# A change to a kernel

A Trainium2 kernel in Tile. Each change is traced through the code before it is run; then its result is given, and at the end why.

## The inputs

From the reference program:

~~~python
D_MODEL = 2048
BATCH = 1
SEQ = 256
DEPTH = 2
N_MIXERS = 2
HEAD_DIM = 128
EPS = 1e-6
FOX_HEADS = D_MODEL // HEAD_DIM
FOX_BLOCK = 128
DIL_PATTERNS = ((128, 1), (512, 4), (2048, 16))
N_GROUPS = len(DIL_PATTERNS)
DIL_SPAN = 128
DIL_HEADS = D_MODEL // (2 * HEAD_DIM)
DIL_V_DIM = D_MODEL // DIL_HEADS
ALIBI_MAX_EXP = 8.0
D_FF = 4 * D_MODEL
N_FOX_LAYERS = (DEPTH + 1) // 2
N_DIL_LAYERS = DEPTH // 2
kernel_name = "fox_dilated_hybrid_trunk"
_drawn_inputs = setup_inputs
def setup_inputs(seed: int = 0) -> dict:
    key = jax.random.key(seed)
    ks = jax.random.split(key, 16)
    D = D_MODEL
    nrm = lambda k, shape, fan_in: jax.random.normal(k, shape, jnp.float32) * fan_in ** -0.5
    x = jax.random.normal(ks[0], (BATCH, SEQ, D), jnp.float32)
    fox_qkv = nrm(ks[1], (N_FOX_LAYERS, D, 3 * FOX_HEADS * HEAD_DIM), D)
    fox_fg = 0.1 * nrm(ks[2], (N_FOX_LAYERS, D, FOX_HEADS), D)
    fox_w_in = jnp.concatenate([fox_qkv, fox_fg], axis=-1)
    fox_b_f = 3.0 + 0.1 * jax.random.normal(ks[3], (N_FOX_LAYERS, FOX_HEADS), jnp.float32)
    fox_q_gain = 1.0 + 0.02 * jax.random.normal(ks[4], (N_FOX_LAYERS, HEAD_DIM), jnp.float32)
    fox_k_gain = 1.0 + 0.02 * jax.random.normal(ks[5], (N_FOX_LAYERS, HEAD_DIM), jnp.float32)
    fox_w_out = nrm(ks[6], (N_FOX_LAYERS, FOX_HEADS * HEAD_DIM, D), FOX_HEADS * HEAD_DIM)
    dil_cols = 2 * N_GROUPS * DIL_HEADS * HEAD_DIM + DIL_HEADS * DIL_V_DIM
    dil_w_in = nrm(ks[7], (N_DIL_LAYERS, D, dil_cols), D)
    dil_q_gain = 1.0 + 0.02 * jax.random.normal(ks[8], (N_DIL_LAYERS, N_GROUPS, HEAD_DIM), jnp.float32)
    dil_k_gain = 1.0 + 0.02 * jax.random.normal(ks[9], (N_DIL_LAYERS, N_GROUPS, HEAD_DIM), jnp.float32)
    dil_w_out = nrm(ks[10], (N_DIL_LAYERS, DIL_HEADS * DIL_V_DIM, D), DIL_HEADS * DIL_V_DIM)
    mix_norm_g = 1.0 + 0.02 * jax.random.normal(ks[11], (DEPTH, D), jnp.float32)
    mlp_norm_g = 1.0 + 0.02 * jax.random.normal(ks[12], (DEPTH, D), jnp.float32)
    mlp_w_up = nrm(ks[13], (DEPTH, D, D_FF), D)
    mlp_w_down = nrm(ks[14], (DEPTH, D_FF, D), D_FF)
    return {"x": x, "fox_w_in": fox_w_in, "fox_b_f": fox_b_f, "fox_q_gain": fox_q_gain,
            "fox_k_gain": fox_k_gain, "fox_w_out": fox_w_out, "dil_w_in": dil_w_in,
            "dil_q_gain": dil_q_gain, "dil_k_gain": dil_k_gain, "dil_w_out": dil_w_out,
            "mix_norm_g": mix_norm_g, "mlp_norm_g": mlp_norm_g,
            "mlp_w_up": mlp_w_up, "mlp_w_down": mlp_w_down}
def setup_inputs(seed=0):
    import zlib
    import numpy as np
    out = dict(_drawn_inputs(seed))
    spreads = {}
    factors = {'fox_b_f': 23.272,
     'fox_q_gain': 8.0,
     'fox_k_gain': 8.0,
     'dil_q_gain': 8.0,
     'dil_k_gain': 8.0,
     'mix_norm_g': 4.687}
    for name, (base, spread) in spreads.items():
        noise = np.random.default_rng([zlib.crc32(name.encode()), seed]).standard_normal(out[name].shape)
        drawn = base * np.exp(spread * noise) if base else spread * noise
        out[name] = __import__('jax').numpy.asarray(drawn.astype(out[name].dtype))
    for name, factor in factors.items():
        out[name] = (out[name] * factor).astype(out[name].dtype)
    return out
~~~

## The kernel

This version passes the check below. Parts that the changes do not touch are left out, as marked.

~~~python
import math
from contextlib import ExitStack
import concourse.bass as bass
import concourse.tile as tile
from concourse import mybir
from concourse.masks import make_identity
from concourse._compat import with_exitstack
F32 = mybir.dt.float32
F32R = mybir.dt.float32r
I32 = mybir.dt.int32
AF = mybir.ActivationFunctionType
ALU = mybir.AluOpType
AX = mybir.AxisListType
PSUM = bass.MemoryType.PSUM
P = 128
D = 2048
S = 256
NT = S // P
NC = 512
NX = D // NC
KC = D // P
DFF = 4 * D
FH = 16
DH = 8
EPS = 1e-6
BIG = 1e30
SCALE = 128.0 ** -0.5
DILATION = (1, 4, 16)
SPAN = 128
N_SLOPES = 3 * DH
RAW_BUFS = 5
W_BUFS = 5
W_SUB = 2
RAW_SUB = 2
PARTS = ((0, 12), (12, 16))
OUT_PARTS = ((0, 12), (12, 14), (14, 16))
S_BUFS = 5
LAST_DOWN_PARTS = ((0, 8), (8, 12), (12, 16))
HC = NC // 2
PRODUCTS = (((0, 1, 5), (1, 0, 0)), ((2, 0, 1), (3, 1, 3)), ((4, 0, 2), (5, 1, 6)))
SUM_TAGS = ("kh3", "kl3", "kh4", "kl4", "kh5", "kl5", "q0", "q1", "q2", "qkw0", "qkw1", "qkw2", "pT", "t1")
WIDE = ((1, 0), (2, 0), (2, 2), (3, 0), (3, 2))
WIDE_AT = ((15, 19, 23, 27, 31, 34, 37, 39, 41, 42, 42, 43), (45, 47, 50, 53, 55, 58, 61, 63, 66, 67, 67, 68),
           (71, 74, 77, 79, 82, 85, 87, 90, 93, 93, 94, 95), (98, 101, 103, 106, 109, 111, 114, 117, 119, 119, 120, 120),
           (122, 125, 127, 130, 133, 135, 138, 141, 143, 143, 144, 145))
UP_ALONE = ((2, 3), (2, 3), (), ())
def wide_slots():
    for (b, n), at in zip(WIDE, WIDE_AT):
        for pr in range(KC // 2):
            yield at[pr], (b, n, 0, pr)
            yield at[pr], (b, n, 1, pr)
            yield at[pr] + (2 if at[pr] == WIDE_AT[0][0] else 1), (b, n, 2, pr)
        for pr in range(0, KC // 2, 2):
            yield at[KC // 2 + pr // 2], (b, n, 3, pr)
class Jobs:
    def __init__(self):
        self.now = 0
        self.live = []
        self.done = set()
        self.running = False
        self.each_step = None
    def spawn(self, gen):
        self.live.append([self.now, None, gen])
        if not self.running:
            self._run()
# ... lines 66 to 81 left out
    def tick(self):
        self.now += 1
        self._run()
        self.each_step()
    def reach(self, key):
        self.done.add(key)
        self._run()
    def need(self, key):
        tries = 0
        while key not in self.done:
            self.tick()
            tries += 1
            assert tries < 10000, key
        if tries: print('NEED', key, tries, self.now)
@with_exitstack
def trunk(ctx: ExitStack, tc, x, fox_w_in, fox_b_f, fox_q_gain, fox_k_gain, fox_w_out, dil_w_in,
          dil_q_gain, dil_k_gain, dil_w_out, mix_norm_g, mlp_norm_g, mlp_w_up, mlp_w_down, out):
    nc = tc.nc
    jobs = Jobs()
    pinned = {}
    shift = [0]
    def clear(steps):
        return steps + (jobs.now + steps + 1 + shift[0]) % 2
    def pin():
        traced = nc.cur_bb.bb.instructions
        at = len(traced)
        while at and traced[at - 1] is not pinned["last"]:
            at -= 1
        for i in traced[at:]:
            before = pinned.get(i.engine)
            if before is not None:
                tc.add_manual_dep(
# ... lines 114 to 118 left out
    const = ctx.enter_context(tc.tile_pool(name="const", bufs=1))
    act = ctx.enter_context(tc.tile_pool(name="act", bufs=1))
    wpool = ctx.enter_context(tc.tile_pool(name="wpool", bufs=1))
    work = ctx.enter_context(tc.tile_pool(name="work", bufs=1))
    small = ctx.enter_context(tc.tile_pool(name="small", bufs=8))
    dram = ctx.enter_context(tc.tile_pool(name="dram", bufs=1, space=bass.MemoryType.DRAM))
    ps_acc = ctx.enter_context(tc.tile_pool(name="ps_acc", bufs=2, space=PSUM))
    ps_tp = ctx.enter_context(tc.tile_pool(name="ps_tp", bufs=2, space=PSUM))
    ps_sc = ctx.enter_context(tc.tile_pool(name="ps_sc", bufs=2, space=PSUM))
    warm = small.tile([P, 1], F32, tag="warm", name="warm", bufs=1)
    pinned["last"] = nc.gpsimd.memset(warm, 0.0).ins
    jobs.each_step = pin
    ident = const.tile([P, P], F32, name="ident")
    make_identity(nc, ident)
    mhalf = const.tile([P, 8], F32, name="mhalf")
    nc.gpsimd.memset(mhalf, -0.5)
    spare = ps_acc.tile([P, NC], F32, tag="acc0", name="spare")
    zeros = work.tile([P, NC], F32R, tag="w", name="zeros", bufs=6)
    nc.vector.memset(zeros.bitcast(F32), 0.0)
    def wake(times):
        for _ in range(times):
            nc.tensor.matmul(spare, zeros[:, 0:P], zeros, start=True, stop=True)
    wake(7)
    gain = const.tile([P, 4 * KC + 8], F32, name="gain")
    MLP_G, FOX_G, DIL_G = 2 * KC + 8, 2 * KC, 2 * KC + 2
    def gain_rows(name, sources):
        rows = work.tile([2 * KC + 8, P], F32, tag="s", name=name, bufs=S_BUFS)
        at = 0
        for src in sources:
            nc.sync.dma_start(rows[at:at + src.shape[0], :], src)
            at += src.shape[0]
        return rows[0:at, :]
    def gain_columns(name, rows, at):
        n = rows.shape[0]
        ps = ps_tp.tile([P, 512], F32, tag="tp", name=f"ps_{name}")
        nc.tensor.transpose(ps[:, :n], rows, ident[:n, :n])
        nc.vector.tensor_copy(gain[:, at:at + n], ps[:, :n])
    per_chunk = "l (c p) -> (l c) p"
    xt = [act.tile([P, NT, NC], F32, tag=f"x{n}", name=f"x{n}") for n in range(NX)]
    xv = x[0].rearrange("(t p) d -> p t d", p=P)
    bf = const.tile([P, FH], F32, name="bf")
    wfs = work.tile([P, KC, 2 * FH], F32R, tag="t1", name="wfs")
    tables = {}
    def distances():
        di = work.tile([P, 3 * P], I32, tag="s", name="di", bufs=S_BUFS)
        nc.gpsimd.iota(di[:, 0:P], pattern=[[-1, P]], base=0, channel_multiplier=1)
        nc.gpsimd.iota(di[:, P:3 * P], pattern=[[-1, 2 * P]], base=P, channel_multiplier=1)
        return di
    def more_constants():
        yield 5
        wf = work.tile([P, KC, FH], F32, tag="t2", name="wf")
        nc.sync.dma_start(wf, fox_w_in[0][:, 3 * D:3 * D + FH].rearrange("(c p) n -> p c n", p=P))
        nc.sync.dma_start(bf, fox_b_f.to_broadcast([P, FH]))
        rows = gain_rows("g_rest", [fox_q_gain, fox_k_gain, dil_q_gain[0], dil_k_gain[0],
                                    mlp_norm_g.rearrange(per_chunk, p=P)])
        di = distances()
        yield 9
        nc.scalar.copy(wfs[:, :, 0:FH], wf)
        nc.vector.tensor_sub(wfs[:, :, FH:2 * FH], wf, wfs[:, :, 0:FH].bitcast(F32))
        jobs.done.add("wf")
        yield 1
        gain_columns("g_rest", rows, FOX_G)
        for c in (FOX_G, DIL_G, DIL_G + 1, DIL_G + 2):
            nc.vector.tensor_scalar_mul(gain[:, c:c + 1], gain[:, c:c + 1], SCALE)
        yield 1
        mask = work.tile([P, 3 * P], F32, tag="t0", name="mask")
        nc.vector.tensor_copy(mask, di)
        nc.vector.tensor_scalar(mask, mask, 0.0, None, ALU.is_ge)
        nc.vector.tensor_scalar(mask, mask, BIG, -BIG, ALU.mult, ALU.add)
        tables["mask"] = mask
        jobs.done.add("mask")
    def dilation_tables():
        yield ("n1", "halves")
        di = distances()
        yield 4
        df = work.tile([P, 3 * P], F32, tag="s", name="df", bufs=S_BUFS)
        nc.vector.tensor_copy(df, di)
        for g, r in enumerate(DILATION):
            t = work.tile([P, 3 * P], F32, tag=f"t{g}", name=f"dist{g}")
            ok = work.tile([P, 3 * P], F32, tag="s", name=f"ok{g}", bufs=S_BUFS)
            nc.vector.tensor_scalar(ok, df, 0.0, None, ALU.is_ge)
            nc.vector.tensor_scalar(t, df, float(SPAN * r), None, ALU.is_le)
            nc.vector.tensor_mul(ok, ok, t)
            yield 4
            if r > 1:
                ri = work.tile([P, 3 * P], I32, tag="s", name=f"ri{g}", bufs=S_BUFS)
                nc.vector.tensor_scalar(ri, di, r - 1, None, ALU.bitwise_and)
                nc.vector.tensor_copy(t, ri)
                nc.vector.tensor_scalar(t, t, 0.0, None, ALU.is_equal)
                nc.vector.tensor_mul(ok, ok, t)
                yield 4
            nc.vector.tensor_mul(t, df, ok)
            nc.vector.tensor_scalar(ok, ok, -BIG, BIG, ALU.mult, ALU.add)
            nc.vector.tensor_add(t, t, ok)
            tables[g] = t
            jobs.done.add(("table", g))
            yield 4
    plan = []
    units = []
    woven = {"count": 0, "due": {}, "do": None}
    def pair_of(w, r, cols):
        at, pieces = 0, []
        for c, width in cols:
            pieces.append(((slice(0, RAW_SUB), slice(at, at + width)),
                           w[r:r + RAW_SUB * P, c:c + width].rearrange("(c p) n -> p c n", p=P)))
            at += width
        return pieces
    def add(w, rows, cols):
        for r in range(rows[0], rows[1], RAW_SUB * P):
            units.append((len(plan), "rows"))
            plan.append(pair_of(w, r, cols))
            for slot in woven["due"].get(woven["count"], ()):
                add_slot(*slot)
            woven["count"] += 1
    def add_slot(w, c, what, pr):
        r = pr * RAW_SUB * P
        if what == 3:
            units.append((len(plan), "rows"))
            plan.append([((slice(0, RAW_SUB), slice(0, NC)),
                          w[r:r + 2 * RAW_SUB * P, c:c + NC].rearrange("(c q p) n -> p c q n", p=P, q=RAW_SUB)[:, :, 0])])
            return
        if what == 0:
            woven["at"] = len(plan)
            for first, by in ((0, NC), (NC, -NC)):
                corner = w[r:r + P, c + first:c + first + NC]
                rows, columns = corner.ap
                crosswise = bass.AP(corner.tensor, corner.offset, [rows, [rows[0] * P + by, RAW_SUB], columns])
                plan.append([((slice(0, RAW_SUB), slice(0, NC)), crosswise)])
        units.append((woven["at"] + 1, ("crossed", "differences", "sums")[what]))
    def add_group(*chunks, parts=PARTS):
        for a, b in parts:
            for w, cols in chunks:
                add(w, (a * P, b * P), cols)
    def add_out(w):
        add_group(*((w, [(n * NC, NC)]) for n in range(3)), parts=OUT_PARTS)
        for n in range(3, NX):
            add(w, (0, D), [(n * NC, NC)])
# ... lines 256 to 259 left out
    def add_mlp(l):
        woven["count"] = 0
        for at, (b, n, what, pr) in wide_slots():
            woven["due"].setdefault(at, []).append((mlp_w_up[l], b * D + n * NC, what, pr))
        for b in range(4):
            if b == 0:
                add_group(*((mlp_w_up[l], [(n * NC, NC)]) for n in range(2)))
            for n in UP_ALONE[b]:
                add(mlp_w_up[l], (0, D), [(b * D + n * NC, NC)])
            down = mlp_w_down[l][b * D:(b + 1) * D]
            together = 3 if b == 3 else 0
            add_group(*((down, [(n * NC, NC)]) for n in range(together)), parts=LAST_DOWN_PARTS)
            for n in range(together, NX):
                add(down, (0, D), [(n * NC, NC)])
        woven["due"] = {}
    add_mlp(0)
    for q4 in range(4):
# ... lines 277 to 284 left out
    issued = {}
    def move(dst, src):
        nc.sync.dma_start(dst, src)
    def hold(whole):
        if "paced" in issued:
            nc.gpsimd.memset(whole, 0.0)
    state = {"raw": 0, "split": 0, "done": 0}
    raws, splits = [], []
    def load():
        i = state["raw"]
        if i >= len(plan):
            return
        t = wpool.tile([P, RAW_SUB, NC], F32, tag="raw", name=f"raw{i}", bufs=RAW_BUFS)
        for (k, columns), src in plan[i]:
            hold(t)
            for rows in [slice(x, x + 1) for x in range(RAW_SUB)] if i == 1 else [None]:
                nc.sync.dma_start(t[:, k if rows is None else rows, columns], src if rows is None else src[:, rows])
        raws.append(t)
        state["raw"] += 1
    def split(parts=(slice(0, W_SUB),)):
        i = state["split"]
        if i >= len(units):
            return
        hi = wpool.tile([P, W_SUB, NC], F32R, tag="wh", name=f"wh{i}", bufs=W_BUFS)
        lo = wpool.tile([P, W_SUB, NC], F32R, tag="wl", name=f"wl{i}", bufs=W_BUFS)
        splits.append((hi, lo))
        state["split"] += 1
        for part in parts:
            split_part(i, part)
        if parts:
            next_load()
    def split_part(i, part):
        n, of = units[i]
        raw, (hi, lo) = raws[n], splits[i]
        if of == "crossed":
            quarters[:] = [work.tile([P, RAW_SUB, NC], F32, tag=x, name=f"{x}_{n}", bufs=1) for x in ("sd", "v")]
            nc.vector.tensor_sub(quarters[0], raw, raws[n - 1][:, 1, :].unsqueeze(1).to_broadcast([P, RAW_SUB, NC]))
        elif of != "rows":
            raw = quarters[("differences", "sums").index(of)]
        nc.scalar.copy(hi[:, part, :], raw[:, part, :])
        nc.vector.tensor_sub(lo[:, part, :], raw[:, part, :], hi[:, part, :].bitcast(F32))
        if of == "crossed":
            nc.vector.tensor_add(quarters[1][:, 0, :], raw[:, 0, :], quarters[0][:, 1, :])
            nc.vector.tensor_sub(quarters[1][:, 1, :], raws[n - 1][:, 0, :], quarters[1][:, 0, :])
    quarters, spent = [], set()
    def next_load():
        n, of = units[state["split"] - 1]
        spent.update({"rows": (n,), "crossed": (n - 1, n)}.get(of, ()))
        while state["done"] in spent:
            state["done"] += 1
        while state["raw"] < min(len(plan), state["done"] + RAW_BUFS):
            load()
    def in_turn(w, apart=NC // 2):
        return w.rearrange("p (b h n) -> p b n h", n=apart, h=2)
    def by_column(acc, apart=NC // 2):
        return acc.rearrange("p (b n h) -> p b h n", n=apart, h=2)
    def halves(t, apart=NC // 2):
        return t.rearrange("p (b h n) -> p b h n", n=apart, h=2)
    used = [0]
    turn = {"next": 0, "only": None}
    def sums(pool=ps_acc, tag=None):
        if tag is None:
            tag = f"acc{turn['next'] if turn['only'] is None else turn['only']}"
            turn["next"] = 1 - turn["next"]
        return [pool.tile([P, NC], F32, tag=tag, name=f"acc{used[0]}_{t}") for t in range(NT)]
# ... lines 350 to 372 left out
    def product(keys, lhs, post):
        acc = sums()
        at_once = turn["only"] is not None
        product_steps(acc, keys, lhs, range(KC), post if at_once else None)
        if not at_once:
            jobs.spawn(post(acc))
    def in_group(new, steps, posts, parts=PARTS):
        banks = []
        for a, b in parts:
            for n, post in enumerate(posts):
                if a == 0:
                    banks.append(new(n))
                steps(banks[n], range(a, b))
                if b == KC:
                    jobs.spawn(post(banks[n]))
    def last_product(keys, lhs, ready):
        parts = [(0, slice(0, NC)), (1, slice(0, S)), (1, slice(S, NC))]
        acc = sums() + [ps_tp.tile([P, NC], F32, tag="tp", name="last")]
# ... lines 391 to 413 left out
    def norm_begin(tag):
        rstd[tag] = small.tile([P, NT], F32, tag="rstd", name=f"rstd_{tag}", bufs=2)
        hT[tag] = [None] * (KC // 2)
        return small.tile([P, NT, NX], F32, tag="ssp", name=f"ssp_{tag}", bufs=2)
    def transposed_by_dma(tag, col, n):
        tiles = []
        for t in range(NT):
            if tag != "n2" and n == 2:
                if t == 0:
                    both = work.tile([P, 3, 3 * P], F32, tag="sd", name=f"turned_{tag}_{n}", bufs=1)
                tile_ = both.rearrange("p a b -> p (a b)")[:, t * NC:(t + 1) * NC]
            else:
                tile_ = work.tile([P, NC], F32, tag="w", name=f"turned_{tag}_{n}_{t}", bufs=6)
            blocks = dram.tile([4, 32, 4, P], F32, tag="blocks", name=f"blocks_{tag}_{n}_{t}", bufs=4)
# ... lines 428 to 437 left out
        for half in range(2):
            pr = n * 2 + half
            both = act.tile([P, 2, 2, S], F32R, tag="hT", name=f"hT_{tag}_{pr}", bufs=KC // 2)
# ... lines 441 to 469 left out
    def room_for(name, pr):
        if pr == 4 or pr == 5:
            both = work.tile([P, 2, 2, P], F32, tag="vw" if pr == 4 else "t1", name=f"room_{name}", bufs=1)
            return both[:, 0], both[:, 1]
        tags = {2: ("bias", "bias"), 3: ("t0", "t2")}.get(pr, ("s", "s"))
        return [work.tile([P, 2, P], F32, tag=of, name=f"room_{name}_{i}", bufs={"s": S_BUFS, "bias": 2}.get(of, 1))
                for i, of in enumerate(tags)]
    def token_sums(tag):
        for pr in range(KC // 2):
            yield (tag, pr)
            yield clear(2 if pr < 4 else 6)
            first, second = rooms[tag, pr]
            a22, a11, a21 = first[:, 1, :], second[:, 0, :], second[:, 1, :]
            nc.vector.tensor_add(a21, a21, a22)
            nc.vector.tensor_sub(a11, a11, a21)
            nc.vector.tensor_add(first, first, a11.unsqueeze(1).to_broadcast([P, 2, P]))
            yield 1 if pr < 4 else 3
            if pr < KC // 2 - 1:
                hi, lo = (work.tile([P, 4, P], F32R, tag=SUM_TAGS[2 * pr + x], name=f"sums_{tag}_{pr}_{x}", bufs=1)
                          for x in range(2))
                of = [(hi[:, 0:2], lo[:, 0:2], first), (hi[:, 2:4], lo[:, 2:4], second)]
            else:
                hi, lo, last = (work.tile([P, 3, P], F32R, tag="s", name=f"sums_{tag}_{pr}_{x}", bufs=S_BUFS) for x in range(3))
                of = [(hi[:, 0:2], lo[:, 0:2], first), (hi[:, 2:3], lo[:, 2:3], second[:, 0:1]),
                      (last[:, 0:1], last[:, 1:2], second[:, 1:2])]
            sumT[tag, pr] = [[x[:, i, :] for x in parts for i in range(x.shape[1])] for parts in list(zip(*of))[0:2]]
            for hi, _, whole in of:
                nc.scalar.copy(hi, whole)
            yield 1
            for hi, lo, whole in of:
                nc.vector.tensor_sub(lo, whole, hi.bitcast(F32))
            jobs.done.add(("sums", tag, pr))
    sumT = {}
    def norm_chain(tag, col, n, ssp, wait, later):
# ... lines 504 to 506 left out
        else:
            for half in range(2):
                pr = n * 2 + half
                both = act.tile([P, 2, 2, S], F32R, tag="hT", name=f"hT_{tag}_{pr}", bufs=KC // 2)
                for i, (pool, of) in enumerate(((ps_tp, "tp"), (ps_sc, "sc"))):
                    pt = pool.tile([P, S], F32, tag=of, name=f"ptx_{tag}_{pr}_{i}")
# ... lines 513 to 523 left out
        for t in range(NT):
            junk = work.tile([P, NC], F32, tag="vw" if tag in ("n0", "n2") else "w", name=f"junk_{tag}_{n}_{t}",
# ... lines 526 to 528 left out
        if n == NX - 1:
            for m in range(NX):
                yield (tag, "n", m)
            ms = small.tile([P, NT], F32, tag="ms", name=f"ms_{tag}", bufs=2)
            rstd[tag, 2] = small.tile([P, NT], F32, tag="rstd2", name=f"rstd2_{tag}", bufs=2)
# ... lines 534 to 539 left out
    def lhs_h(tag):
        def get(k):
            both = hT[tag][k // 2]
            return both[:, k % 2, 0, :], both[:, k % 2, 1, :]
        return get
    def keys_h(tag):
        return lambda k: (tag, k // 2)
    def qk_chain(acc, tag, key, parts):
        yield (tag, "rstd")
        sq = []
        for t in range(NT):
            s = work.tile([P, NC], F32, tag="w", name=f"sq_{key}_{t}", bufs=6)
            nc.scalar.activation(halves(s), by_column(acc[t]), AF.Square, scale=rstd[tag][:, t:t + 1])
            sq.append(s)
        ss = small.tile([P, NT, 4], F32, tag="ss", name=f"ss_{key}")
# ... lines 555 to 557 left out
        rq = small.tile([P, NT, 4], F32, tag="rq", name=f"rq_{key}")
# ... lines 559 to 561 left out
        for t in range(NT):
            nc.vector.tensor_scalar_mul(rq[:, t, :], rq[:, t, :], rstd[tag][:, t:t + 1])
            q = work.tile([P, 4, P], F32, tag="w", name=f"qn_{key}_{t}", bufs=6)
# ... lines 565 to 569 left out
            blocks = dram.tile([4, 32, 4, P], F32, tag="blocks", name=f"blocks_{key}_{t}", bufs=4)
# ... lines 571 to 598 left out
    def v_chain(acc, tag, key, dst):
        yield (tag, "rstd")
        whole, v_hi, v_lo = dst
        by_rstd = [rstd[tag][:, t:t + 1] for t in range(NT)]
        nc.scalar.activation(halves(v_hi), by_column(acc[0]), AF.Copy, scale=by_rstd[0])
        nc.scalar.activation(halves(whole), by_column(acc[1]), AF.Copy, scale=by_rstd[1])
        yield 1
        nc.vector.scalar_tensor_tensor(halves(v_lo), by_column(acc[0]), by_rstd[0], halves(v_hi).bitcast(F32),
                                       ALU.mult, ALU.subtract)
        jobs.done.add(key)
    oT = {}
    def by_token(po):
        return po[:, 0:S].rearrange("p (n b) -> p b n", b=2)
    def pv(pt_sb, vt, cols, o_hi, o_lo, name, apart):
        for i, c in enumerate(cols):
            if i:
                yield 1
            po = ps_sc.tile([P, 512], F32, tag="sc", name=f"po_{name}_{i}")
# ... lines 617 to 626 left out
    def p_turned(p, name, landing):
        turned = work.tile([P, 4, 3, 32], F32, tag="s", name=f"turned_{name}", bufs=S_BUFS)
        nc.vector.transpose(turned.rearrange("p j b r -> p b j r"), p.rearrange("p (b j c) -> p b j c", b=3, c=32))
        blocks = dram.tile([4, 32, 4, 3 * 32], F32, tag="pblocks", name=f"pblocks_{name}", bufs=4)
        for i in range(4):
            move(blocks[:, :, i, :].rearrange("j c x -> c j x"),
                 turned[32 * i:32 * i + 32].rearrange("p j b r -> p j (b r)"))
        yield 5
        move(turned.rearrange("p i b r -> p (i b r)"), blocks.rearrange("j c i x -> (j c) (i x)"))
        yield clear(landing)
        return turned
    def p_split(turned, name):
        both = work.tile([P, 2, S], F32R, tag="pT", name=f"pT_{name}", bufs=1)
        p_hi, p_lo = both[:, 0], both[:, 1]
        first = turned.rearrange("p i b r -> p b i r")[:, 0:2]
        hi, lo = (x.rearrange("p (b i r) -> p b i r", b=2, i=4) for x in (p_hi, p_lo))
        nc.scalar.copy(hi, first)
        yield 2
        nc.vector.tensor_sub(lo, first, hi.bitcast(F32))
        return p_hi, p_lo, turned[:, :, 2, :]
    def heads_pairs(name, slot):
        whole = work.tile([P, 2, 2, P], F32, tag=f"qkw{slot}", name=f"{name}w", bufs=1)
        q = work.tile([P, 2, 2, P], F32R, tag=f"q{slot}", name=f"{name}q", bufs=1)
        k = [work.tile([P, 2, S], F32R, tag=f"k{x}{slot + 3}", name=f"{name}k{x}", bufs=1) for x in "hl"]
        return (whole[:, 0], q[:, 0], q[:, 1]), (whole[:, 1], *k)
    def values(name):
        whole = work.tile([P, NC], F32, tag="vw", name=f"{name}w", bufs=1)
        both = work.tile([P, 2, NC], F32R, tag="v", name=f"{name}hl", bufs=1)
        return whole, both[:, 0], both[:, 1]
    def scores(ps, t, q, k, i):
        (q_whole, q_hi, q_lo), (k_whole, k_hi, k_lo) = q, k
        if t == 0:
            nc.tensor.matmul(ps[:, 0:P], q_whole[:, i, :], k_whole[:, i, :], start=True, stop=True)
            return
        for x, (a, b) in enumerate(((q_hi, k_hi), (q_hi, k_lo), (q_lo, k_hi))):
            nc.tensor.matmul(ps[:, P:3 * P], a[:, i, :], in_turn(b[:, i, :], P // 2), start=x == 0, stop=x == 2)
    c_q = const.tile([P, NT, FH], F32, name="c_q")
    negc = dram.tile([FH, 3 * P], F32, tag="negc", name="negc", bufs=1)
    def gate(tag):
        pf = ps_sc.tile([2 * FH, 2 * S], F32, tag="sc", name="pf")
        for k in range(KC):
            both = hT[tag][k // 2][:, k % 2]
            nc.tensor.matmul(pf, wfs[:, k, :], both.rearrange("p x s -> p (x s)"), start=k == 0, stop=k == KC - 1)
        jobs.spawn(gate_chain(tag, pf))
    def gate_chain(tag, pf):
        yield (tag, "rstd")
        tri = work.tile([P, P], F32, tag="s", name="tri", bufs=S_BUFS)
# ... lines 674 to 676 left out
        ones = work.tile([P, P], F32, tag="s", name="ones", bufs=S_BUFS)
        nc.gpsimd.memset(ones, 1.0)
        f = work.tile([2 * FH, S], F32, tag="s", name="g_f", bufs=S_BUFS)
# ... lines 680 to 682 left out
        pft = ps_sc.tile([P, NT, 2 * FH], F32, tag="sc", name="pft")
        for t in range(NT):
            nc.tensor.transpose(pft[:, t, :], f[:, t * P:(t + 1) * P], ident[:2 * FH, :2 * FH])
        z = small.tile([P, NT, FH], F32, tag="g_z", name="g_z", bufs=1)
# ... lines 687 to 690 left out
        neg = small.tile([P, NT, FH], F32, tag="g_n", name="g_n", bufs=1)
        nc.vector.tensor_scalar(neg, z, -1.0, None, ALU.mult)
        nc.vector.tensor_tensor(neg, neg, z, ALU.min)
        e = small.tile([P, NT, FH], F32, tag="g_e", name="g_e", bufs=1)
        nc.scalar.activation(e, neg, AF.Exp)
        yield 1
        u = small.tile([P, NT, FH], F32, tag="g_u", name="g_u", bufs=1)
# ... lines 698 to 700 left out
        u2 = small.tile([P, NT, FH], F32, tag="g_u2", name="g_u2", bufs=1)
        nc.vector.tensor_mul(u2, u, u)
        s = small.tile([P, NT, FH], F32, tag="g_s", name="g_s", bufs=1)
# ... lines 704 to 708 left out
        lf = small.tile([P, NT, FH], F32, tag="g_lf", name="g_lf", bufs=1)
        nc.vector.scalar_tensor_tensor(lf, s, -2.0, z, ALU.mult, ALU.add)
        yield 10
        pc = ps_sc.tile([P, NT, FH], F32, tag="sc", name="pc")
# ... lines 713 to 717 left out
        pct = ps_sc.tile([FH, S], F32, tag="sc", name="pct")
        for t in range(NT):
            nc.tensor.transpose(pct[:, t * P:(t + 1) * P], c_q[:, t, :], ident)
        ct = work.tile([FH, 3 * P], F32, tag="s", name="g_ct", bufs=S_BUFS)
# ... lines 722 to 725 left out
    def fox_head(j, hh, qT, kT, vt):
        h = 4 * j + hh
        at = ((3, 7, 12, 16) if j == 3 else (3, 8, 18, 22))[hh]
# ... lines 729 to 734 left out
        bias = work.tile([P, 3 * P], F32, tag="bias", name=f"bias{h}", bufs=2)
# ... lines 736 to 742 left out
        ps = ps_sc.tile([P, 512], F32, tag="sc", name=f"sc_f{h}")
        for t in range(NT):
            scores(ps, t, qT[hh // 2], kT[hh // 2], hh % 2)
        s = work.tile([P, 3 * P], F32, tag="s", name=f"s_f{h}", bufs=S_BUFS)
        nm = small.tile([P, NT], F32, tag="nm", name=f"nm_f{h}")
        den = small.tile([P, NT], F32, tag="den", name=f"den_f{h}")
# ... lines 749 to 762 left out
        turned = yield from p_turned(s, f"f{h}", 5 if j == 3 else 6)
# ... lines 764 to 766 left out
        if ("f", j) not in oT:
            oT["f", j] = tuple(
                act.tile([P, 4, S], F32R, tag=f"aT{x}", name=f"oTf{x}_{h}", bufs=KC // 4) for x in "hl")
        hi, lo = oT["f", j]
        yield from pv(pt_sb, vt, [hh * P], [hi[:, hh, :]], [lo[:, hh, :]], f"f{h}", int(j < 3))
        jobs.done.add(("of", h))
    def dil_head(q4, i, qTs, kTs, vt):
# ... lines 774 to 777 left out
        s = work.tile([P, 3, 3 * P], F32, tag="sd", name=f"sd{h}", bufs=1)
        for g in range(3):
            yield ("table", g)
            ps = ps_sc.tile([P, 512], F32, tag="sc", name=f"sc_d{h}_{g}")
# ... lines 782 to 787 left out
        nm = small.tile([P, NT], F32, tag="nm", name=f"nm_d{h}")
        den = small.tile([P, NT], F32, tag="den", name=f"den_d{h}")
# ... lines 790 to 798 left out
        p = work.tile([P, 3 * P], F32, tag="s", name=f"p_d{h}", bufs=S_BUFS)
# ... lines 800 to 803 left out
        turned = yield from p_turned(p, f"d{h}", 6 if q4 == 3 else 10)
# ... lines 805 to 807 left out
        if ("d", q4) not in oT:
            oT["d", q4] = tuple(
                act.tile([P, 4, S], F32R, tag=f"aT{x}", name=f"oTd{x}_{h}", bufs=KC // 4) for x in "hl")
        hi, lo = (x[:, 2 * i:2 * i + 2] for x in oT["d", q4])
        yield from pv(pt_sb, vt, [i * S, i * S + P], [hi[:, 0, :], hi[:, 1, :]], [lo[:, 0, :], lo[:, 1, :]], f"d{h}", int(q4 < 3))
        jobs.done.add(("od", h))
    def dilated(tag):
        for q4 in range(4):
            qTs, kTs = zip(*(heads_pairs(f"d{q4}_{g}", g) for g in range(3)))
            vt = values(f"dv{q4}")
            def heads_post(g):
                return lambda acc: qk_chain(acc, tag, ("dqk", q4, g),
                                            [(0, 2, DIL_G + g, qTs[g]), (2 * P, 2, DIL_G + 3 + g, kTs[g])])
            def value_post(acc):
                return v_chain(acc, tag, ("dv", q4), vt)
            if q4 == 0:
                in_group(lambda n: sums(), lambda acc, ks: product_steps(acc, keys_h(tag), lhs_h(tag), ks),
                         [value_post, heads_post(0)])
            for g in range(1 if q4 == 0 else 0, 3):
                product(keys_h(tag), lhs_h(tag), heads_post(g))
            for i in range(2):
                jobs.spawn(dil_head(q4, i, qTs, kTs, vt))
            if q4:
                product(keys_h(tag), lhs_h(tag), value_post)
    def add_chain(acc, n, then, ready, scale, late):
        yield scale and (scale, "rstd") or 0
        for t in range(NT):
            at = halves(xt[n][:, t, :])
            if late:
                for h in range(2):
                    of, bufs = ("bias", 2) if t == 0 else (("t0", "t2")[h], 1)
                    y = work.tile([P, HC], F32, tag=of, name=f"y_{scale}_{n}_{t}_{h}_{used[0]}", bufs=bufs)
# ... lines 840 to 851 left out
    def final_add(n, tag):
        def ready(acc, t, cols):
            at = halves(xt[n][:, t, :])[:, 0, :, cols.start // 2:cols.stop // 2]
            sums = acc.rearrange("p (n h) -> p h n", h=2)
            nc.vector.scalar_tensor_tensor(at, sums, rstd[tag, 2][:, t:t + 1], at, ALU.mult, ALU.add)
            dst = out[0][t * P:(t + 1) * P, n * NC:(n + 1) * NC].rearrange("p (h n) -> p h n", h=2)
            (nc.scalar if cols.start else nc.sync).dma_start(dst[:, :, cols.start // 2:cols.stop // 2], at)
        return ready
    def out_proj(keys, lhs, then=None, ready=None, scale=None, group=0, parts=OUT_PARTS, late=False):
        posts = [lambda acc, n=n: add_chain(acc, n, then, ready, scale, late) for n in range(NX)]
        if group:
            in_group(lambda n: sums(*(() if n < 2 else (ps_sc, "sc") if scale else (ps_tp, "tp"))),
                     lambda acc, ks: product_steps(acc, keys(0), lhs, ks), posts[0:group], parts)
        for n in range(group, NX):
            if ready is not None and n == NX - 1:
                last_product(keys(n), lhs, final_add(n, scale))
            else:
                product(keys(n), lhs, posts[n])
    def store(n, t):
        nc.sync.dma_start(out[0][t * P:(t + 1) * P, n * NC:(n + 1) * NC], xt[n][:, t, :])
    def up_chain(acc, key, n, aT):
        yield 0
        rows = [work.tile([P, NC], F32, tag="w", name=f"a_{key}_{n}_{t}", bufs=6) for t in range(NT)]
        for t in range(NT):
            nc.scalar.activation(halves(rows[t]), by_column(acc[t]), AF.Relu)
        yield clear(1)
        def squared(t):
            nc.scalar.activation(rows[t], rows[t], AF.Square)
            return rows[t]
        yield from turn_up(squared, key, n, aT)
    def turn_up(squared, key, n, aT, free=None, behind=None):
        rows = [squared(t) for t in range(NT)]
        yield 2
        held, tiles = [], []
        def write(t):
            for i in range(4):
                nc.gpsimd.dma_start(held[t][:, :, i, :].rearrange("j c x -> c j x"),
                                    tiles[t][32 * i:32 * i + 32].rearrange("p (j x) -> p j x", j=4))
        for t in range(NT):
            tiles.append(work.tile([P, NC], F32, tag="w", name=f"turned_{key}_{n}_{t}", bufs=6))
            held.append(dram.tile([4, 32, 4, P], F32, tag="held", name=f"held_{key}_{n}_{t}", bufs=16))
            nc.vector.transpose(tiles[t].rearrange("p (j b r) -> p b j r", j=4, b=4),
                                rows[t].rearrange("p (b j c) -> p b j c", j=4, c=32))
            if t:
                write(t - 1)
            yield 1
        write(NT - 1)
        yield 1
        if free:
            yield (*free[:3], free[3] - 1)
        back = []
        for t in range(NT):
            yield 1
            back.append(work.tile([P, NC], F32, tag="w", name=f"back_{key}_{n}_{t}", bufs=6))
            move(back[t], held[t].rearrange("j c i x -> (j c) (i x)"))
        yield clear(6)
        if free:
            yield free
        if behind:
            yield behind
        hi, lo = (act.tile([P, 4, S], F32R, tag=f"aT{x}", name=f"aT{x}_{key}_{n}", bufs=KC // 4) for x in "hl")
        jobs.done.add((key, "room", n))
        parts = []
        for t in range(NT):
            src = back[t].rearrange("p (i b r) -> p b i r", i=4, b=4)
            ah, al = (x[:, :, t * P:(t + 1) * P].rearrange("p b (i r) -> p b i r", i=4) for x in (hi, lo))
            nc.scalar.copy(ah, src)
            parts.append((al, src, ah))
            if t:
                al, src, ah = parts[t - 1]
                nc.vector.tensor_sub(al, src, ah.bitcast(F32))
            yield 1
        al, src, ah = parts[-1]
        nc.vector.tensor_sub(al, src, ah.bitcast(F32))
        aT[n] = (hi, lo)
        jobs.done.add((key, n))
    def wide_chain(banks, tag, b, n, aT):
        key = f"{tag}a{b}"
        yield 0
        tiles = [work.tile([P, NC], F32, tag="w" if i != 1 else "vw", name=f"c_{key}_{n}_{i}", bufs=6 if i != 1 else 1)
                 for i in range(3)]
        c12, c21, c22 = (halves(x) for x in tiles)
        p1, p3, p7, p5, p6, p4 = (by_column(x) for x in banks)
        nc.scalar.copy(c12, p1)
        yield 1
        nc.vector.tensor_sub(c12, c12, p6)
        nc.vector.tensor_add(c21, p7, c12)
        yield 1
        nc.vector.tensor_sub(c22, c21, p5)
        nc.vector.tensor_sub(c12, c12, p5)
        yield 1
        nc.vector.tensor_add(c12, p3, c12)
        nc.vector.tensor_add(c21, p4, c21)
        yield clear(1)
        def squared(*rows):
            def of(t):
                for f in (AF.Relu, AF.Square):
                    nc.scalar.activation(rows[t], rows[t], f)
                return rows[t]
            return of
        jobs.spawn(turn_up(squared(tiles[0], tiles[2]), key, n + 1, aT, (tag, "free", b - 1, n + 1), (key, "room", n)))
        yield (key, "crossed", n)
        first = work.tile([P, NC], F32, tag="w", name=f"c_{key}_{n}_3", bufs=6)
        nc.scalar.activation(halves(first), p1, AF.Relu)
        yield clear(1)
        if (b, n) == WIDE[-1]:
            jobs.done.add((tag, "halves"))
        yield from turn_up(squared(first, tiles[1]), key, n, aT, (tag, "free", b - 1, n))
    def slot_steps(tag, banks, what, pr, then):
        hi, lo = splits[used[0]]
        for bank, i, a, of in [(0, i, 4, pr + i) for i in range(2)] if what == 3 else [(*x, pr) for x in PRODUCTS[what]]:
            wh, wl = (in_turn(w[:, i, :]) for w in (hi, lo))
            if a < 4:
                ah, al = (x[a] for x in sumT[tag, of])
            else:
                ah, al = (hT[tag][of][:, a % 2, x, (a - 4) // 2 * P:((a - 4) // 2 + 1) * P] for x in range(2))
            alone = {"skip_group_check": bank == 0}
            nc.tensor.matmul(banks[bank], ah, wh, start=what < 3 and of == 0, stop=False, **alone)
            nc.tensor.matmul(banks[bank], ah, wl, start=False, stop=False, **alone)
            nc.tensor.matmul(banks[bank], al, wh, start=False, stop=of == KC // 2 - 1, **alone)
        then()
        used[0] += 1
        split()
        shift[0] ^= 1
        jobs.tick()
    def mlp(tag, **after):
        aTs = [{} for b in range(4)]
        banks = []
        def one(b, n, what, pr):
            if pr == 0 and what in (0, 2):
                pools = ((ps_acc, f"acc{1 - turn['only']}"),) if what else ((ps_tp, "tp"), (ps_sc, "sc"))
                banks[2 * what:] = [pool.tile([P, NC], F32, tag=of, name=f"wide_{tag}_{b}_{n}_{of}{i}")
                                    for pool, of in pools for i in range(2)]
            if what < 3:
                jobs.need(("sums", tag, pr))
            def then():
                if what == 2 and pr == KC // 2 - 1:
                    jobs.spawn(wide_chain(list(banks), tag, b, n, aTs[b]))
                if what == 3 and pr == KC // 2 - 2:
                    jobs.reach((f"{tag}a{b}", "crossed", n))
            slot_steps(tag, banks, what, pr, then)
        jobs.spawn(token_sums(tag))
        woven.update(count=0, do=one, due={})
        for at, slot in wide_slots():
            woven["due"].setdefault(at, []).append(slot)
        for b in range(4):
            key = f"{tag}a{b}"
            aT = aTs[b]
            posts = [lambda acc, n=n, key=key, aT=aT: up_chain(acc, key, n, aT) for n in range(4)]
            if b == 0:
                only = turn["next"]
                in_group(lambda n: sums(), lambda acc, ks: product_steps(acc, keys_h(tag), lhs_h(tag), ks), posts[0:2])
                turn["only"] = only
            for n in UP_ALONE[b]:
                product(keys_h(tag), lhs_h(tag), posts[n])
            def chunks(n):
                def at(k):
                    if n == NX - 1:
                        jobs.done.add((tag, "free", b, k // 4 - 1))
                    return key, k // 4
                return at
            if b == 3:
                turn.update(next=turn["only"], only=None)
            out_proj(chunks,
                     lambda k: (aT[k // 4][0][:, k % 4, :], aT[k // 4][1][:, k % 4, :]),
                     scale=tag, group=3 if b == 3 else 0, parts=LAST_DOWN_PARTS, **(after if b == 3 else {"late": True}))
            jobs.done.add((tag, "free", b, NX - 1))
        woven["do"] = None
    def normed(tag, col, wait=lambda n: 2, later=lambda n: 2):
        ssp = norm_begin(tag)
        return lambda n: norm_chain(tag, col, n, ssp, wait(n), later(n))
    first = normed("n0", 0, lambda n: (0, 3, 5, 9)[n], lambda n: (13, 12, 9, 7)[n])
    first_raw = wpool.tile([P, RAW_SUB, NC], F32, tag="raw", name="raw0", bufs=RAW_BUFS)
# ... lines 1025 to 1027 left out
    def load_x(n, lo=0, hi=NC):
        hold(xt[n])
        nc.sync.dma_start(xt[n][:, :, lo:hi], xv[:, :, n * NC + lo:n * NC + hi])
# ... lines 1031 to 1039 left out
    for what in (lambda: load_x(1), load, load, lambda: load_x(2), load):
# ... lines 1041 to 1053 left out
    def opening():
        yield 1
        split_part(1, row_blocks[1])
        next_load()
        yield 2
        split(row_blocks)
        yield 1
        split()
        for _ in range(5):
            yield 2
            split()
        yield 1
        del issued["opening"]
        while state["split"] - used[0] < W_BUFS:
            yield 4
            split()
    for n in range(1, NX):
        jobs.spawn(first(n))
    jobs.spawn(opening())
    jobs.spawn(more_constants())
    tag = "n0"
    for j in range(4):
# ... lines 1076 to 1084 left out
        for hh in range(4):
            jobs.spawn(fox_head(j, hh, qT, kT, vt))
        product(keys_h(tag), lhs_h(tag), lambda acc: v_chain(acc, tag, ("fv", j), vt))
    out_proj(lambda n: lambda k: ("of", k),
             lambda k: (oT["f", k // 4][0][:, k % 4, :], oT["f", k // 4][1][:, k % 4, :]),
             normed("n1", MLP_G), group=3)
    jobs.spawn(dilation_tables())
    mlp("n1", then=normed("n2", KC))
    dilated("n2")
    out_proj(lambda n: lambda k: ("od", k // 2),
             lambda k: (oT["d", k // 4][0][:, k % 4, :], oT["d", k // 4][1][:, k % 4, :]),
             normed("n3", MLP_G + KC), group=3)
    mlp("n3", ready=store)
    while jobs.live:
        jobs.tick()
_INS = ["x", "fox_w_in", "fox_b_f", "fox_q_gain", "fox_k_gain", "fox_w_out", "dil_w_in", "dil_q_gain",
        "dil_k_gain", "dil_w_out", "mix_norm_g", "mlp_norm_g", "mlp_w_up", "mlp_w_down"]
_OUTS = [((1, 256, 2048), "float32")]
def kernel(**inputs):
# ... lines 1104 to 1110 left out
    for name in _INS:
        a = _np.ascontiguousarray(inputs[name])
        arrays[f"in_{name}_dram"] = a
        args.append(nc.dram_tensor(f"in_{name}_dram", a.shape, _mybir.dt.from_np(a.dtype), kind="ExternalInput").ap())
    for i, (shape, dtype) in enumerate(_OUTS):
        dt = _mybir.dt.from_np(_np.dtype(dtype))
        args.append(nc.dram_tensor(f"out_{i}_dram", shape, dt, kind="ExternalOutput").ap())
# ... lines 1118 to 1123 left out
~~~

## The check

Each version is built for the chip and then run in the instruction-level simulator with its race detector on. The run must end, and the outputs must be finite and agree with the reference within bounds. A version can fail by a data race, a semaphore race, a deadlock, NaN or inf, wrong values, a read of memory that it has not written, or a refusal by the build. The simulator fills memory that was never written with NaN and refuses most reads of bytes that still belong to an earlier tile. Tile gives a tile its slot at its first write; tiles of one tag take their slots in the order in which the code first writes them, while other ready work may be reordered; a deadlock over slots is found when the kernel is built.

## Change 1, to the kernel above

~~~diff
--- before.py
+++ after.py
@@ -39,11 +39,13 @@
 HC = NC // 2
 PRODUCTS = (((0, 1, 5), (1, 0, 0)), ((2, 0, 1), (3, 1, 3)), ((4, 0, 2), (5, 1, 6)))
 SUM_TAGS = ("kh3", "kl3", "kh4", "kl4", "kh5", "kl5", "q0", "q1", "q2", "qkw0", "qkw1", "qkw2", "pT", "t1")
-WIDE = ((1, 0), (2, 0), (2, 2), (3, 0), (3, 2))
-WIDE_AT = ((15, 19, 23, 27, 31, 34, 37, 39, 41, 42, 42, 43), (45, 47, 50, 53, 55, 58, 61, 63, 66, 67, 67, 68),
-           (71, 74, 77, 79, 82, 85, 87, 90, 93, 93, 94, 95), (98, 101, 103, 106, 109, 111, 114, 117, 119, 119, 120, 120),
-           (122, 125, 127, 130, 133, 135, 138, 141, 143, 143, 144, 145))
-UP_ALONE = ((2, 3), (2, 3), (), ())
+WIDE = ((1, 0), (1, 2), (2, 0), (2, 2), (3, 0), (3, 2))
+WIDE_AT = ((15, 18, 20, 23, 26, 28, 31, 33, 35, 36, 36, 37),
+           *(tuple(at + x for x in (0, 2, 4, 6, 8, 10, 12, 14, 15, 16, 16, 16)) for at in range(39, 112, 18)))
+AHEAD = (12, 16)
+UP_ALONE = ((2, 3), (), (), ())
+def is_ahead(l, b, n, pr):
+    return WIDE.index((b, n)) * KC // 2 + pr < AHEAD[l]
 def wide_slots():
     for (b, n), at in zip(WIDE, WIDE_AT):
         for pr in range(KC // 2):
@@ -230,20 +232,27 @@
             for slot in woven["due"].get(woven["count"], ()):
                 add_slot(*slot)
             woven["count"] += 1
-    def add_slot(w, c, what, pr):
+    def crosswise(w, r, c, by):
+        corner = w[r:r + P, c + (0 if by > 0 else NC):c + (0 if by > 0 else NC) + NC]
+        rows, columns = corner.ap
+        return bass.AP(corner.tensor, corner.offset, [rows, [rows[0] * P + by, RAW_SUB], columns])
+    kept = {}
+    def add_slot(w, c, what, pr, ahead=None):
         r = pr * RAW_SUB * P
         if what == 3:
             units.append((len(plan), "rows"))
             plan.append([((slice(0, RAW_SUB), slice(0, NC)),
                           w[r:r + 2 * RAW_SUB * P, c:c + NC].rearrange("(c q p) n -> p c q n", p=P, q=RAW_SUB)[:, :, 0])])
             return
+        whole = (slice(0, RAW_SUB), slice(0, NC))
+        if ahead is not None:
+            units.append((len(plan), "rows"))
+            plan.append([(whole, (ahead, what - 1) if what else crosswise(w, r, c, -NC))])
+            return
         if what == 0:
             woven["at"] = len(plan)
-            for first, by in ((0, NC), (NC, -NC)):
-                corner = w[r:r + P, c + first:c + first + NC]
-                rows, columns = corner.ap
-                crosswise = bass.AP(corner.tensor, corner.offset, [rows, [rows[0] * P + by, RAW_SUB], columns])
-                plan.append([((slice(0, RAW_SUB), slice(0, NC)), crosswise)])
+            for by in (NC, -NC):
+                plan.append([(whole, crosswise(w, r, c, by))])
         units.append((woven["at"] + 1, ("crossed", "differences", "sums")[what]))
     def add_group(*chunks, parts=PARTS):
         for a, b in parts:
@@ -260,7 +269,8 @@
     def add_mlp(l):
         woven["count"] = 0
         for at, (b, n, what, pr) in wide_slots():
-            woven["due"].setdefault(at, []).append((mlp_w_up[l], b * D + n * NC, what, pr))
+            woven["due"].setdefault(at, []).append(
+                (mlp_w_up[l], b * D + n * NC, what, pr, (l, b, n, pr) if what < 3 and is_ahead(l, b, n, pr) else None))
         for b in range(4):
             if b == 0:
                 add_group(*((mlp_w_up[l], [(n * NC, NC)]) for n in range(2)))
@@ -297,6 +307,8 @@
         t = wpool.tile([P, RAW_SUB, NC], F32, tag="raw", name=f"raw{i}", bufs=RAW_BUFS)
         for (k, columns), src in plan[i]:
             hold(t)
+            if isinstance(src, tuple):
+                src = kept[src[0]][src[1]]
             for rows in [slice(x, x + 1) for x in range(RAW_SUB)] if i == 1 else [None]:
                 nc.sync.dma_start(t[:, k if rows is None else rows, columns], src if rows is None else src[:, rows])
         raws.append(t)
@@ -334,6 +346,29 @@
             state["done"] += 1
         while state["raw"] < min(len(plan), state["done"] + RAW_BUFS):
             load()
+    def sums_ahead(l, start):
+        yield start
+        diagonal, crossed = (act.tile([P, RAW_SUB, NC], F32, tag=f"aT{x}", name=f"ahead_{l}_{x}", bufs=KC // 4) for x in "hl")
+        for i in range(AHEAD[l]):
+            (b, n), pr = WIDE[i * 2 // KC], i % (KC // 2)
+            at = mlp_w_up[l], pr * RAW_SUB * P, b * D + n * NC
+            move(crossed, crosswise(*at, -NC))
+            move(diagonal, crosswise(*at, NC))
+            yield clear(6)
+            first, second = (crossed[:, x, :] for x in range(2))
+            q11, q22 = (diagonal[:, x, :] for x in range(2))
+            nc.vector.tensor_sub(crossed, crossed, q22.unsqueeze(1).to_broadcast([P, RAW_SUB, NC]))
+            yield 2
+            nc.vector.tensor_add(q22, q22, first)
+            nc.vector.tensor_add(q22, q22, second)
+            yield 2
+            nc.vector.tensor_sub(q11, q11, q22)
+            kept[l, b, n, pr] = [dram.tile([P, RAW_SUB, NC], F32, tag=f"kept{x}", name=f"kept_{l}_{i}_{x}", bufs=sum(AHEAD))
+                                 for x in range(2)]
+            nc.gpsimd.dma_start(kept[l, b, n, pr][0], crossed)
+            yield 1
+            nc.gpsimd.dma_start(kept[l, b, n, pr][1], diagonal)
+            yield 6
     def in_turn(w, apart=NC // 2):
         return w.rearrange("p (b h n) -> p b n h", n=apart, h=2)
     def by_column(acc, apart=NC // 2):
@@ -931,9 +966,10 @@
         tiles = [work.tile([P, NC], F32, tag="w" if i != 1 else "vw", name=f"c_{key}_{n}_{i}", bufs=6 if i != 1 else 1)
                  for i in range(3)]
         c12, c21, c22 = (halves(x) for x in tiles)
+        p1 = by_column(banks[0])
+        nc.scalar.copy(c12, p1)
+        yield (key, "pieces", n)
         p1, p3, p7, p5, p6, p4 = (by_column(x) for x in banks)
-        nc.scalar.copy(c12, p1)
-        yield 1
         nc.vector.tensor_sub(c12, c12, p6)
         nc.vector.tensor_add(c21, p7, c12)
         yield 1
@@ -957,10 +993,10 @@
         if (b, n) == WIDE[-1]:
             jobs.done.add((tag, "halves"))
         yield from turn_up(squared(first, tiles[1]), key, n, aT, (tag, "free", b - 1, n))
-    def slot_steps(tag, banks, what, pr, then):
+    def slot_steps(tag, banks, what, pr, then, turned=False):
         hi, lo = splits[used[0]]
         for bank, i, a, of in [(0, i, 4, pr + i) for i in range(2)] if what == 3 else [(*x, pr) for x in PRODUCTS[what]]:
-            wh, wl = (in_turn(w[:, i, :]) for w in (hi, lo))
+            wh, wl = (in_turn(w[:, 1 - i if turned else i, :]) for w in (hi, lo))
             if a < 4:
                 ah, al = (x[a] for x in sumT[tag, of])
             else:
@@ -976,20 +1012,25 @@
         jobs.tick()
     def mlp(tag, **after):
         aTs = [{} for b in range(4)]
-        banks = []
+        pairs = {}
         def one(b, n, what, pr):
+            banks = pairs.get((b, n))
             if pr == 0 and what in (0, 2):
                 pools = ((ps_acc, f"acc{1 - turn['only']}"),) if what else ((ps_tp, "tp"), (ps_sc, "sc"))
-                banks[2 * what:] = [pool.tile([P, NC], F32, tag=of, name=f"wide_{tag}_{b}_{n}_{of}{i}")
+                if what == 0:
+                    banks = pairs[b, n] = []
+                banks += [pool.tile([P, NC], F32, tag=of, name=f"wide_{tag}_{b}_{n}_{of}{i}")
                                     for pool, of in pools for i in range(2)]
             if what < 3:
                 jobs.need(("sums", tag, pr))
             def then():
+                if what == 0 and pr == KC // 2 - 1:
+                    jobs.spawn(wide_chain(banks, tag, b, n, aTs[b]))
                 if what == 2 and pr == KC // 2 - 1:
-                    jobs.spawn(wide_chain(list(banks), tag, b, n, aTs[b]))
+                    jobs.reach((f"{tag}a{b}", "pieces", n))
                 if what == 3 and pr == KC // 2 - 2:
                     jobs.reach((f"{tag}a{b}", "crossed", n))
-            slot_steps(tag, banks, what, pr, then)
+            slot_steps(tag, banks, what, pr, then, what == 2 and is_ahead(int(tag == "n3"), b, n, pr))
         jobs.spawn(token_sums(tag))
         woven.update(count=0, do=one, due={})
         for at, slot in wide_slots():
@@ -1072,6 +1113,7 @@
     jobs.spawn(opening())
     jobs.spawn(more_constants())
     tag = "n0"
+    jobs.spawn(sums_ahead(0, 30))
     for j in range(4):
         qT, kT = zip(*(heads_pairs(f"f{j}_{i}", i) for i in range(2)))
         vt = values(f"fv{j}")
@@ -1090,6 +1132,7 @@
              normed("n1", MLP_G), group=3)
     jobs.spawn(dilation_tables())
     mlp("n1", then=normed("n2", KC))
+    jobs.spawn(sums_ahead(1, 4))
     dilated("n2")
     out_proj(lambda n: lambda k: ("od", k // 2),
              lambda k: (oT["d", k // 4][0][:, k % 4, :], oT["d", k // 4][1][:, k % 4, :]),
~~~

### Trace

1. The diff, hunk by hunk.
 - Constants: six `WIDE` pairs, new `WIDE_AT`, `AHEAD = (12, 16)`, `UP_ALONE` loses b=1, `is_ahead`.
 - `add_slot`: an ahead slot plans its own `"rows"` unit per `what`, sourced from `crosswise(..., -NC)` or a key into `kept`.
 - `load`: a tuple source becomes a `kept` DRAM tile.
 - `sums_ahead`: two tiles on `aTh`/`aTl`, Sync loads, VectorE sums, Pool DMAs to `kept0`/`kept1` (bufs 28).
 - `wide_chain`: copies `p1`, then waits on `"pieces"`.
 - `slot_steps`: `turned` swaps the half index.
 - `mlp`: bank lists per pair; the chain is spawned after `what == 0`.
 - Two spawns of `sums_ahead`.

2. Arithmetic of the stored sums. `crosswise(*at, -NC)` gives [A12, A21]; `+NC` gives [A11, A22]. `tensor_sub(crossed, crossed, q22...)` leaves [A12−A22, A21−A22], which equals the old `quarters[0]`. Then q22 becomes A22+(A12−A22)+(A21−A22) = A12+A21−A22, and q11 becomes A11 minus that. The old `quarters[1]` held these as [A12+A21−A22, A11−…]; the new tile holds them reversed. `w[:, 1 - i if turned else i, :]` undoes this for `what == 2`, and `is_ahead` gates it with the same indices as the plan. For `what == 1`, `(ahead, what - 1)` is index 0, crossed. Values agree up to rounding order.

3. Index agreement. `WIDE.index(...) * KC // 2 + pr` is 8·index+pr; the producer's `WIDE[i * 2 // KC], i % 8` inverts it. For l=0, i=11 is pair (1,2), pr 3; pr 4 onward uses the old crossed path. `woven["at"]` is rewritten only by a non-ahead `what == 0`. Slots at 39, 41, 43 place `what == 2` one count after, so the next `what == 0` never precedes the current sums. In the first pair the sums of pr 0 sit at 17, before 18. Closed.

4. Raw ring. An ahead unit adds `(n,)` to `spent`, one plan entry each, in order; `done` advances over it. Mixed crossed units still spend n−1 and n. Closed.

5. Bank list. `what == 0, pr == 0` sets `banks = pairs[b, n] = []` and `+=` extends that list in place by tp0, tp1, sc0, sc1. At `what == 2, pr == 0` two acc tiles are added. The chain indexes only `banks[0]` before `"pieces"` and unpacks six after it; `reach` fires at `what == 2, pr == 7`, with the same key. Lengths fit.

6. Is `p1` complete when copied early? Bank 0 gets products only from `what == 0` and `what == 3`. The matmul with `of == KC // 2 - 1` carries stop, and the spawn comes after pr 7. `what == 3` slots start at offset 15, later than the copy at 14, so the copy is the intended partial sum. The PSUM page allows a synchronised read in mid-group, and Tile orders the two. Then `first` reads it after `"crossed"`. Closed.

7. Successive pairs share tp, sc and acc banks. The last `what == 3` is at offset 16, the next pair starts at 18. The vector reads begin at `"pieces"` (offset 15) and take a few ticks; the ReLU of `p1` follows `"crossed"`. These reads depend on no later pair, so release precedes or is merely waited for.

8. Outputs of (1,0) and (1,2) wait for b=0's `"free"` marks, set in the n=3 down pass at counts 56 to 64. Meanwhile each pair parks four `held` DRAM tiles: eight in all. The `w` ring keeps only c12 a little longer. Order of `aT` writes is kept by `free` and `room`.

9. Space and legality. [P,2,512] F32 is 4096 bytes, equal to the aT tile [P,4,256]. No new SBUF tag exists. The VectorE operands are SBUF F32, element-aligned, in place with exact overlap; the VectorE page's overlap warning concerns partial overlap. Pool DMAs use no PSUM.

10. Does `kept` exist, in Python, before `load` asks? The `shift[0] ^= 1` per slot and the parity in `clear` suggest two ticks per ordinary unit; `product_steps` is partly left out. From start 30, each trip takes about 7+2+2+1+6 = 18 ticks: kept 0 at 41, kept 5 at 131, kept 11 at about 239. Fox has roughly 128 units, or 256 ticks, and the first ahead load is near unit 133. For l=1, kept 15 comes near 285, before the second MLP after 256 dilated ticks and 64 of projection. DRAM tiles are tracked by Tile, so read follows write.

11. The slots of `aTh` and `aTl`: four each. Attention also writes four tiles (`oT["f", j]`), all live until the projection's last pass. Is there a moment with five? The pair of ahead tiles must be finished before `oT["f", 3]` is first written, or the later vector operations, pinned behind that write, could never release the slot. The last vector operation is near tick 239. Heads of j=3 are spawned near 144+32 = 176, then wait for the transposed keys, softmax, `p_turned` and `pv`: about 220 plus every tick `need` spent in the opening. The estimate falls short by some 20 ticks, and `fox_head`, `qk_chain`, `pin` and `product_steps` are partly left out, so neither side can be shown.

12. The same for l=1: last vector operation near 285 after spawn; `oT["d", 3]` is written by heads spawned near 240 plus about 40 of chain, plus any `need` ticks waiting for the "n2" norm. These two are close as well. Load timing alone would permit AHEAD[0] = 16, since items 12 to 15 load much later; 12 and 16 both fall near the fourth oT write, which fits counts set by this slot limit.

13. Weighing. Values, indices, banks, raw ring and DRAM order close on printed lines. The riskiest new access is `oT["f", 3]` taking the slot of `diagonal`/`crossed`; no printed line closes it fully, and a failure there would be a slot deadlock at build. Because the tick estimate depends on unseen lines and the counts fit the limit, the forecast leans to a pass, with deadlock second.

Verdict before the run: it passes the check (chance of passing: 62 in 100).

### Result

The version deadlocked.

~~~text
DeadlockException: Deadlock detected!
Tile oTfh_12_3438 (needed by I-3445, InstTensorCopy from kernel.py::659) is waiting for a slot of tag 'aTh' of pool 'act' (bufs=4); all of that tag's slots are held by ahead_0_h_684, oTfh_0_1338, oTfh_4_2050, oTfh_8_2763.
Tile raw119_3459 (needed by I-3460, InstDMACopy from kernel.py::313) is waiting for a slot of tag 'raw' of pool 'wpool' (bufs=5); all of that tag's slots are held by raw114_3309, raw115_3332, raw116_3372, raw117_3395, raw118_3427.
If the tiles on a line above must be live at the same time, raise bufs= for their tag or give some of them another tag.
  line 1161, in kernel: with _tile.TileContext(nc) as tc:
~~~

## Trying a fix

Step 11 found this fault: `oTfh_12` is `oT["f", 3]`, the fifth tile in the four slots of `aTh`, beside `oTfh_0`, `oTfh_4`, `oTfh_8` and `ahead_0_h`, which is `diagonal`. Its write, I-3445, precedes the last trip, so 18-tick trips are too slow; step 12 names the same hazard for `oT["d", 3]`.

~~~diff
--- before.py
+++ after.py
@@ -369,5 +369,5 @@
             yield 1
             nc.gpsimd.dma_start(kept[l, b, n, pr][1], diagonal)
-            yield 6
+            yield 3
     def in_turn(w, apart=NC // 2):
         return w.rearrange("p (b h n) -> p b n h", n=apart, h=2)
~~~

With the parity of `clear(6)`, a trip falls from 18 ticks to 14. The twelfth ends near tick 195; the failing write likely comes near 218, at two ticks for each of about 109 units. The sixteenth ends near 225 after its spawn, before the last dilated heads at 240. Earlier loads wait for stores under Tile's ordering. Both `AHEAD` counts stay. The risk is a later fault in the wide pairs, which this build stop hid. Chance of passing: 68 in 100.

The patched version passed the check.

The pass confirms that 14-tick trips let the tile go in time, and the patch cures the fault for the check; the patched version was not run on a chip. It gives up three ticks between a store and the next load. The margin of some 20 ticks rests on left-out lines, as the forecast's "likely" says, and no key enforces it. The same `yield` serves l=1, where the old timing was not run.

## Why change 1 failed

A tile keeps its slot until its last access, read or write, has finished. One `diagonal` serves all `AHEAD[0]` trips, and that access is the last `nc.gpsimd.dma_start(kept[l, b, n, pr][1], diagonal)`. Four attention groups fill the four slots, so nothing that this DMA depends on may be held behind the fourth group's first write. `pin` adds ordering edges between an engine's traced instructions, so trips traced after that write are held behind it, through VectorE operations that wait for it or through loads that queue behind `raw119`. Part of `pin` and the copy in `pv` are left out, so which of these edges closed the cycle is inferred. Before the change no fifth tile shared the tag in attention.

On a chip. The build stops while the instructions are being ordered, so no program exists and nothing reaches a chip.

The trace in hindsight. Step 11 named the right slots and cycle, then step 13 leaned to a pass. The false support is step 12: "which fits counts set by this slot limit" takes the constants as proof that they were measured. Step 11's own figures, 239 for the last vector operation against about 220 plus the ticks of `need` for the write, pointed to failure unless `need` had spent some 20 ticks.

A bound that rests mostly on printed lines was unused; the ticks per unit and the call of `need` lie in `product_steps`, which is partly left out. `OUT_PARTS` begins with `(0, 12)`: three chunks of six units, 18 in all, precede the first `("of", 12)`. At the trace's two ticks per unit, the projections' 96 units end near 192 and those 18 near 228, so the fourth group must be written before 240 unless `need` stalls.

Step 12's second suspicion, at l=1, was not reached by the failing run. The patched version keeps 16 trips there but shortens each.

To carry over. When a long background loop borrows a slot of a tag that later holds all of its `bufs` tiles at once, find the loop's last use of the tile, DMAs included, and the first write that needs its slot. The build deadlocks if that use, or anything it depends on, is held behind that write; where the code fixes each engine's order, comparing their steps is the way to look for this.
